# A change to a kernel

A Trainium2 kernel in raw Bass. Each change is traced through the code before it is run; then its result is given, and at the end why.

## The inputs

From the reference program:

~~~python
D_MODEL = 1024
BATCH = 1
SEQ = 512
DEPTH = 1
CHUNK = 64
N_MEM = 256
HEAD_DIM = 64
D_MIX = D_MODEL
FOX_HEADS = D_MIX // 2 // HEAD_DIM
CHK_HEADS = D_MIX // 2 // HEAD_DIM
D_FOX = FOX_HEADS * HEAD_DIM
D_CHK = CHK_HEADS * HEAD_DIM
LEFT_CHUNKS = 8
BAND = (LEFT_CHUNKS + 1) * CHUNK
MAX_REL = 128
N_REL = 2 * MAX_REL + 1
Q_BLOCK = 128
MEM_HEADS = 4
MEM_HEAD_DIM = D_MODEL // MEM_HEADS
D_FF = 4 * D_MODEL
EPS = 1e-6
D_IN = 3 * D_FOX + FOX_HEADS + 3 * D_CHK
DEPTH_2 = 2
N_MIXERS = 2
CONV_WIDTH = 31
HGRN_HEADS = 8
HGRN_DK = D_MODEL // HGRN_HEADS
HGRN_DV = D_MODEL // HGRN_HEADS
FORGET_DIM = HGRN_HEADS * HGRN_DK
D_FF_2 = 4 * D_MODEL
N_CONV_LAYERS = (DEPTH_2 + 1) // 2
N_HGRN_LAYERS = DEPTH_2 // 2
_drawn_inputs = setup_inputs
def setup_inputs(seed=0):
    out = dict(first_inputs(seed))
    for name, value in second_inputs(seed + 1).items():
        if name != "x":
            out[name + "_2"] = value
    return out
def setup_inputs(seed=0):
    import zlib
    import numpy as np
    out = dict(_drawn_inputs(seed))
    spreads = {}
    factors = {'norm1_g_2': 6.932,
     'norm2_g_2': 3.176,
     'ada_b_2': 4.649,
     'conv_dw_b_2': 25.792,
     'conv_ln_g_2': 8.0,
     'conv_ln_b_2': 45.76,
     'hgrn_lb_logits_2': 8.0,
     'hgrn_gn_g_2': 8.0}
    for name, (base, spread) in spreads.items():
        noise = np.random.default_rng([zlib.crc32(name.encode()), seed]).standard_normal(out[name].shape)
        drawn = base * np.exp(spread * noise) if base else spread * noise
        out[name] = __import__('jax').numpy.asarray(drawn.astype(out[name].dtype))
    for name, factor in factors.items():
        out[name] = (out[name] * factor).astype(out[name].dtype)
    return out
~~~

## The kernel

This version passes the check below. Parts that the changes do not touch are left out, as marked.

~~~python
import itertools
from contextlib import ExitStack
import numpy as np
import concourse.bass as bass
from concourse import mybir
F = mybir.dt.float32
FR = mybir.dt.float32r
U32 = mybir.dt.uint32
ALU = mybir.AluOpType
ACT = mybir.ActivationFunctionType
AX = mybir.AxisListType
ADD, MUL, SUB, MAX, MIN = ALU.add, ALU.mult, ALU.subtract, ALU.max, ALU.min
T = 512
KB = 8
EPS = 1e-6
NEG = -1.0e30
# ... lines 17 to 27 stand in the diff
                  ("ff_pre", 8), ("ff_post", 8), ("n1", 16), ("n2", 16), ("ada_b", 96), ("dw", 8 * TAPS),
                  ("dw_b", 8), ("ln_g", 8), ("ln_b", 8), ("lbl", 16), ("gn", 8), ("final", 8), ("c", 8)]:
# ... lines 30 to 34 left out
class Flag:
    def __init__(self, sem):
        self.sem, self.value, self.of, self.counted = sem, 0, {}, False
    def up(self, *key, by=1):
        self.value += by
        self.of[key] = self.value
        return self.sem, by
    def at(self, *key):
        return self.sem, self.of[key] if self.counted else 0
# ... lines 44 to 46 left out
    def wait_ge(self, sem, value):
        if self.e is not None and self.met.get(id(sem), 0) < value:
            self.met[id(sem)] = value
            self.e.wait_ge(sem, value)
# ... lines 51 to 53 left out
    def wait_ge(self, sem, value):
        return self
class Slots:
    def __init__(self, n):
        self.free = [(i, ()) for i in range(n)]
    def get(self):
        return self.free.pop(0)
    def put(self, i, *events):
        self.free.append((i, events))
def run(gen):
    for _ in gen:
        pass
def weave(main, side, ratio, start=0.0):
    acc = start
    for _ in main:
# ... lines 69 to 73 left out
    for _ in side:
# ... lines 75 to 106 left out
    for i, _ in enumerate(rounds):
# ... lines 108 to 112 left out
    for _ in work:
        pass
def direct(blk):
    return blk in (0, KB - 1)
def conv_first(blk):
    return 15 if blk < KB - 1 else 11
# ... lines 119 to 124 left out
class Schedule:
    def __init__(self):
# ... lines 127 to 133 stand in the diff
    def do(self, kind, **kw):
        kw["kind"] = kind
        self.items.append(kw)
    def take(self, name, k0, c0, nc_, ahead=True, keep=False):
        n = len(self.pieces)
        self.pieces.append((name, k0, c0, nc_))
        self.lows(1 if keep else 99)
        if ahead:
            self.highs(n + NSPLIT)
        if n == 0:
            self.lows()
        return n
# ... lines 146 to 165 left out
    def lows(self, most=99):
# ... lines 167 to 169 left out
    def linear(self, tag, name, k0, c0, ncols, src, ev, width=T, nc_=256, before=None, lag=False, fresh=0, hold=1, keep=False, step=2, ahead=True, between=None):
# ... lines 171 to 220 left out
        scale = norm["scale"](0)
        for half in range(2):
# ... lines 223 to 245 left out
        parts = []
# ... lines 247 to 254 left out
        self.piece_done[n] = parts[-1]["key"]
        for p in parts:
            self.lin.put(p["b"], *ev(tag, p["i"], 0, p["b"], p["key"]))
    def linear_tm(self, tag, name, k0, c0, ncols, src, ev, width=T, keep=False):
# ... lines 259 to 272 left out
    def square(self, tag, j, blk, after, last=False, by="pool", half=None):
        if last:
            s, free = self.tmps.get() if half != 1 else (self.tail[0], ())
            self.tail = (s, ("act", "sq", tag, j))
            self.do("square", tag=tag, j=j, blk=blk, s=s, after=after, free=free, add=None, half=half)
            return
        if self.nsq == 0:
            self.do("square", tag=tag, j=j, blk=blk, s=None, after=after, free=self.acc, add=None, half=None)
            self.acc = (("act", "sq", tag, j),)
        else:
            s, free = self.tmps.get() if half != 1 else (self.part[0], ())
            self.do("square", tag=tag, j=j, blk=blk, s=s, after=after, free=free, add=self.acc, by=by, half=half)
            self.to_add = dict(tag=tag, j=j, s=s, add=self.acc)
            if half == 0:
                self.part = (s, ((by, "acc", tag, j, 0),))
                return
            self.tmps.put(s, (by, "acc", tag, j))
# ... lines 290 to 308 stand in the diff
            self.do("busy", tag=tag, n=busy, b=b, after=after)
            self.lin.put(b, ("mm", "busy", tag))
            self.acc = (("mm", "busy", tag),)
    def close_half(self, tag, size, half, out=None):
        b, after = self.lin.get()
        key, tail = ("mm", "sum", tag), self.tail
        self.do("close", tag=tag, size=size, b=b, after=after, total=self.acc if half else self.part[1], tail=tail, key=key,
                rstd_free=() if half else self.rstd_free, out=out, half=half)
        self.lin.put(b, ("act", "ln", tag) if half else ("act", "ln", tag, 0))
        if half:
# ... lines 319 to 332 stand in the diff
            self.ncol += 1
        self.do("soft_max", us=us, add=add)
# ... lines 335 to 338 left out
    def pair(self, g, p, rows):
        blk, id_ = 4 * g + p, (g, p, rows[-1])
# ... lines 341 to 354 left out
        for units in heads:
            slot, free = self.lslots.get()
# ... lines 357 to 399 left out
    def pairs(self):
# ... lines 401 to 403 left out
        for g in range(2):
            for p in range(4):
# ... lines 406 to 412 left out
                    for h in (2 * p, 2 * p + 1):
                        self.do("rel_mask", h=h, sc=h % 2)
# ... lines 415 to 460 stand in the diff
        for j in range(KB):
            s, free = self.tmps.get()
            self.do("mod", tag=tag, j=j, s=s, half=half,
                    after=(*free, (*self.x_event(before, j), *(end if j >= KB - 2 else ()))))
            if j:
                self.do("mod_lo", tag=tag, j=j - 1, s=held, half=half)
                self.tmps.put(held, ("lo", tag, j - 1, *end))
            held = s
            yield
        self.do("mod_lo", tag=tag, j=KB - 1, s=held, half=half)
        self.tmps.put(held, ("lo", tag, KB - 1, *end))
        if half != 0:
            self.rstd_free = (("dve", "mod", tag, KB - 1),)
# ... lines 474 to 477 left out
        return dict(close=lambda half: self.close_half(tag, 1024, half), scale=lambda half: self.scale(tag, before, half),
                    second=second)
    def ffn(self, tag, w1, r1, w2, r2, src, scaled, ev2, between=None, norm=None):
# ... lines 481 to 499 left out
    def to_x(self, tag, gate, before, last, part=0):
        def ev(t, j, b, half=None):
# ... lines 502 to 508 left out
    def build(self):
        do = self.do
# ... lines 511 to 513 left out
        src = ("h", "mix")
# ... lines 515 to 568 left out
        def rest():
            yield from self.linear("q2", "w_in", 0, 256, 256, src, to_q(2), lag=True)
            yield from self.linear("k2", "w_in", 0, 768, 256, src, to_k(2), lag=True)
            yield from self.linear("q4", "w_in", 0, 1544, 256, src, to_q(4), lag=True)
            yield from self.linear("k4", "w_in", 0, 2056, 256, src, to_k(4), lag=True)
            yield from self.linear_tm("v1", "w_in", 0, 2568, 512, src, to_v(1))
            yield from self.linear("q6", "w_in", 0, 1800, 256, src, to_q(6), lag=True)
            for j in range(4):
                do("mem", j=j)
            yield from mem_squares()
            yield from self.linear("k6", "w_in", 0, 2312, 256, src, to_k(6), lag=True)
            yield from mem_kv()
# ... lines 581 to 586 left out
        def mem_kv():
# ... lines 588 to 595 left out
            def to_mv(t, i, c, b, key):
                do("ev_mv", lin=key, i=i, c=c, b=b)
                return (("act", "mv", i, c),)
# ... lines 599 to 607 stand in the diff
                do("mix_lo", j=j - 1, s=held)
                self.tmps.put(held, ("lo", "y", j - 1))
# ... lines 610 to 612 left out
        self.rstd_free = (("dve", "ynorm", KB - 1),)
        def to_block(tag):
            def ev(t, j, b):
                if j == KB - 1:
                    self.square(tag, j, ("bank", b), (("mm", "lin", t, j),), last=True)
                do("ev_block", tag=tag, lin=t, j=j, b=b)
                if j < KB - 1:
# ... lines 620 to 626 stand in the diff
            self.rstd_free = (("dve", "mq", j),)
            return (("dve", "mq", j),)
        queries = (self.linear("mq", "w_mq", 0, 0, 1024, ("h", "mem_pre"), to_mq,
                        before=lambda: self.close("mem_pre", 1024), fresh=4, hold=5))
# ... lines 631 to 657 left out
        for _ in range(12):
            next(queries)
        outward = self.linear("w_mo", "w_mo", 0, 0, 1024, ("h", "mo"), to_block("mem_post"), fresh=2, step=1)
        for n, _ in enumerate(stagger((munit(h, i) for h in range(4) for i in range(4)), 1)):
# ... lines 662 to 667 left out
        def to_y(q):
            def ev(t, j, b):
                do("ev_y", q=q, lin=t, j=j, b=b)
# ... lines 671 to 676 stand in the diff
            do("cond")
# ... lines 678 to 680 left out
            for ch in range(6):
# ... lines 682 to 693 left out
                do("ada_sum", ch=ch, b=b, after=after)
# ... lines 695 to 702 stand in the diff
        shifts, chain, slots, abank = Slots(2), {}, {}, {}
        def to_a(t, j, b):
            abank[t[1]] = b
            return (("dve", "u", t[1]),)
        def to_u(blk):
            def ev(t, j, b):
                s, free = self.tmps.get()
                do("ev_u", lin=t, b=b, s=s, a=abank[blk], blk=blk, after=free)
                self.tmps.put(s, ("dve", "u", blk))
                return (("act", "sig", blk),)
            return ev
        def taps_dve(blk, ks):
            for k in ks:
                if k == 0:
                    chain[blk] = self.obk.get()
                do("tap", blk=blk, k=k, o=chain[blk][0], after=chain[blk][1] if k == 0 else (), last=k == conv_first(blk) - 1)
                if k == conv_first(blk) - 1:
                    self.obk.put(chain[blk][0], ("dve", "tap", blk, k))
        def taps_pe(blk):
            b, free = self.lin.get()
            do("conv_pe", blk=blk, k0=conv_first(blk), slot=slots[blk], b=b, after=free)
            shifts.put(slots[blk], ("mm", "conv", blk))
            return b
        def conv_sum(blk, b):
            do("conv_sum", blk=blk, b=b, taps=conv_first(blk))
            self.lin.put(b, ("dve", "c", blk))
            if blk < EARLY:
# ... lines 730 to 751 stand in the diff
            mu["s"], free = self.tmps.get()
            do("ln_mean", b=mu["b"], after=after, total=self.acc, s=mu["s"], free=free)
# ... lines 754 to 800 stand in the diff
        do("conv_sum", blk=KB - 1, b=last, taps=conv_first(KB - 1))
        self.lin.put(last, ("dve", "c", KB - 1))
        do("ln_var", j=KB - 2, b=vb, after=(), first=False, last=False)
        db, free = self.lin.get()
# ... lines 805 to 812 left out
        b, after = self.lin.get()
# ... lines 814 to 817 left out
        self.acc = (("mm", "mean"),)
# ... lines 819 to 826 left out
        self.rstd_free = (("dve", "lng", KB - 1),)
# ... lines 828 to 833 left out
        src = ("h", "r1")
# ... lines 835 to 946 left out
        final = []
# ... lines 948 to 963 left out
        first = self.paced(itertools.chain(project(0), beside_scan(0)))
        for _ in range(12 + lead):
# ... lines 966 to 970 left out
        alongside((next(last) for _ in range(7)), self.paced(beside_scan(KB - 1)), [16 / 7.3 * p for p in pace])
# ... lines 972 to 1011 left out
        rb = {}
# ... lines 1013 to 1024 left out
def build_program(nc, a):
    plan = Schedule()
    with ExitStack() as ctx:
        def sem(name):
            return ctx.enter_context(nc.semaphore(name))
        def sb(stack, name, shape, dt=F):
            return stack.enter_context(nc.sbuf_tensor(name, shape, dt))
# ... lines 1032 to 1044 left out
        s_mm = Flag(sem("s_psum_ready"))
        s_whi, s_wlo, s_wlo_pool = (Flag(sem(f"s_weight_{n}")) for n in ("high", "low", "low_by_pool"))
        s_hi, s_lo = Flag(sem("s_block_high")), Flag(sem("s_block_low"))
        s_act, s_dve, s_pool = Flag(sem("s_act_tile")), Flag(sem("s_dve_tile")), Flag(sem("s_pool_tile"))
        flags = {"mm": s_mm, "act": s_act, "dve": s_dve, "pool": s_pool, "hi": s_hi, "lo": s_lo}
        LANDED = 16
        xT = sb(ctx, "xT", [128, KB, T])
# ... lines 1052 to 1056 left out
        tmp = sb(ctx, "tmp", [128, NTMP, T])
        rstd = sb(ctx, "rstd", [128, T])
        nacc = sb(ctx, "nacc", [128, T])
# ... lines 1060 to 1062 left out
        mod = sb(ctx, "mod", [128, 96])
        modA = sb(ctx, "modA", [128, 32])
        ident, ones = cst[:, 0:128], cst[:, 128:256]
        banks = [ctx.enter_context(nc.psum_tensor(f"bank{i}", [128, T], F)) for i in range(8)]
        def vc(name, j):
            return vec[:, VEC[name] + j:VEC[name] + j + 1]
# ... lines 1069 to 1077 left out
        with ExitStack() as st:
            st.enter_context(nc.sbuf_tensor("keep", [128, 26, T], F))
            mP = sb(st, "mP", [128, 2, 2, T])
        with ExitStack() as st:
            hidH = sb(st, "hidH", [128, KB, T], FR)
# ... lines 1083 to 1088 stand in the diff
            uc = sb(st, "uc", [128, KB, T + 31])
            yc = sb(st, "yc", [128, KB, T])
# ... lines 1091 to 1104 left out
        def view(t, offset, dims, p0=0, parts=None):
            base = t[:]
# ... lines 1107 to 1112 stand in the diff
        mq = [qk[:, j, :] for j in range(8)]
        ymix = [qk[:, 12 + j, :] for j in range(4)] + [vt[:, 1, j, :] for j in range(4)]
        cond = small[:, 200:208]
        lb, lo = small[:, 208:216], small[:, 216:224]
        def block(name, j):
            if name in ("ymix", "bank"):
                return ymix[j] if name == "ymix" else banks[j][:]
# ... lines 1120 to 1126 stand in the diff
            return (hidH, hidL) if src[0] == "hid" else (hH, hL)
        def piece(n):
            name, k0, c0, nc_ = plan.pieces[n]
# ... lines 1130 to 1136 left out
        def first_half(x):
            name, k0, c0, nc_ = plan.pieces[0]
# ... lines 1139 to 1159 left out
        def event(ev):
            if ev[0] == "x":
                return s_x[ev[1]], LANDED
            if ev[0] == "rows":
                return s_rows, LANDED
            return flags[ev[0]].at(*ev[1:])
# ... lines 1166 to 1182 left out
        def tensor_program(pe):
            mm = pe.e.matmul
            for it in plan.items:
                kind = it["kind"]
# ... lines 1187 to 1193 stand in the diff
                    c, end = cols(it["half"]) if it.get("half") is not None else (slice(0, it["width"]), ())
                    ready = end if it.get("split") else ()
# ... lines 1196 to 1242 left out
                elif kind == "close_rows":
# ... lines 1244 to 1246 left out
                    pe.wait_ge(*event(it["tail"][1]))
# ... lines 1248 to 1252 left out
                elif kind == "close" and it["total"] is not None:
# ... lines 1254 to 1258 left out
                    if tail is not None:
                        pe.wait_ge(*event((*tail[1], *end)))
                        m = mm(out[:, c], ones, tmp[:, tail[0], c], start=False, stop=True)
                    m.then_inc(*s_mm.up("sum", it["tag"], *end))
                elif kind == "busy":
# ... lines 1264 to 1273 stand in the diff
                    pe.wait_ge(*s_dve.at("k", blk))
                    for u in it["us"]:
                        pb, i, w, c0 = u["pb"], u["i"], u["w"], u["c0"]
# ... lines 1277 to 1279 left out
                elif kind in ("turn", "mturn"):
                    u = it["u"]
                    pe.wait_ge(*s_dve.at("div", u["id"]))
                    c0 = u.get("c0", 0)
# ... lines 1284 to 1430 left out
        def scalar_program(act):
# ... lines 1432 to 1442 left out
            for it in plan.items:
# ... lines 1444 to 1472 left out
                elif kind == "close_rows":
# ... lines 1474 to 1479 left out
                    do(out, out, ACT.Exp, scale=-0.5).then_inc(*s_act.up("row_rstd", it["tag"]))
                elif kind == "close":
                    r = rstd[:]
                    if it["tag"] == "fox":
                        r = yr[:]
                        act.wait_ge(*s_pool.at("bias", (0, 7, 3)))
# ... lines 1486 to 1488 left out
                    root = banks[it["out"][0]][:] if it["out"] else r
# ... lines 1490 to 1492 left out
                    act.wait_ge(*event((*it["key"], *end)))
                    do(r[:, c], banks[it["b"]][:, c], ACT.Ln, bias=vc("eps", 0), scale=1.0 / it["size"]).then_inc(
# ... lines 1495 to 1500 stand in the diff
                elif kind == "out" and it["by"] == "act":
                    store(act, it)
                elif kind == "out_gain":
# ... lines 1504 to 1514 stand in the diff
                    act.wait_ge(*s_act.at("row_rstd", "mix"))
                    do(vt[:, g, i, c:c + 256], banks[it["b"]][:, 0:256], ACT.Copy, scale=small[:, 224 + i:225 + i]).then_inc(
                        *s_act.up("v", g, i, c))
                elif kind == "ev_gate":
# ... lines 1519 to 1524 left out
                    do(e, e, ACT.Exp, scale=-1.0).then_inc(*s_act.up("gate", 2))
                    act.wait_ge(*s_act.at("gate", 2))
                    do(e, e, ACT.Ln, bias=1.0).then_inc(*s_act.up("gate", 3))
                elif kind == "soft_exp":
                    for u in it["us"]:
                        c = u["c"]
                        nm, rs = small[:, c + 1:c + 2], small[:, c + 2:c + 3]
                        c0 = u.get("c0", 0)
                        L = Lb[:, u["l"], c0:c0 + u["w"]]
# ... lines 1534 to 1811 left out
        def vector_program(dve):
            e = dve.e
            for it in plan.items:
# ... lines 1815 to 1849 left out
                    e.scalar_tensor_tensor(out=qk[:, it["blk"], :], in0=banks[it["b"]][:], scalar=0.125, in1=rstd[:],
                                           op0=MUL, op1=MUL).then_inc(*s_dve.up("q", it["blk"]))
# ... lines 1852 to 1856 left out
                    e.tensor_tensor(qk[:, 8 + it["blk"], :], banks[it["b"]][:], rstd[:], MUL).then_inc(
                        *s_dve.up("k", it["blk"]))
# ... lines 1859 to 1916 left out
                    e.tensor_copy(qk[:, it["blk"], :], banks[6 + it["o"]][:]).then_inc(*s_dve.up("y", it["blk"]))
# ... lines 1918 to 1924 left out
                elif kind == "ev_mk":
# ... lines 1926 to 1929 left out
                    dve.wait_ge(*s_pool.at("macc", 7))
                    e.tensor_tensor(mkv[:, j, :], banks[it["b"]][:, 0:256], mr[:, 0:256], MUL).then_inc(*s_dve.up("mk", j))
                elif kind == "mix_norm":
# ... lines 1933 to 1935 left out
                    if j < 4:
                        dve.wait_ge(*s_act.at("rstd", "fox"))
                    else:
                        dve.wait_ge(*s_act.at("rstd", "chk"))
                    dve.wait_ge(*s_dve.at("y", j))
                    e.scalar_tensor_tensor(out=tmp[:, it["s"], :], in0=qk[:, j, :], scalar=vc("mix_out", j),
                                           in1=yr[:] if j < 4 else rstd[:], op0=MUL, op1=MUL).then_inc(
                        *s_dve.up("ynorm", j))
                elif kind == "mix_lo":
# ... lines 1945 to 1950 stand in the diff
                    dve.wait_ge(*s_act.at("rstd", tag))
                    dve.wait_ge(*(s_dve.at("y", 3, j) if tag == "ff_post" else s_act.at("y", tag, j)))
                    for ev in it.get("after", ()):
                        dve.wait_ge(*event(ev))
                    e.scalar_tensor_tensor(out=y if it["z"] is None else banks[it["z"]][:], in0=y, scalar=vc(GAIN[tag], j),
                                           in1=rstd[:] if it["rb"] is None else banks[it["rb"]][:], op0=MUL,
                                           op1=MUL).then_inc(*s_dve.up("post", tag, j))
                elif kind == "post_x" and not it["pool"]:
                    tag, j = it["tag"], it["j"]
                    dve.wait_ge(*s_dve.at("post", tag, j))
                    if tag == "mix_post":
                        dve.wait_ge(s_x[j // 2], LANDED)
                    else:
                        dve.wait_ge(*event(plan.x_event("mem_post" if tag == "ff_post" else "mix_post", j)))
                    z = block(it["src"], j) if it["z"] is None else banks[it["z"]][:]
                    e.tensor_tensor(xT[:, j, :], xT[:, j, :], z, ADD).then_inc(*s_dve.up("x", tag, j))
# ... lines 1967 to 1975 left out
                    e.scalar_tensor_tensor(out=hL[:, j, :], in0=xT[:, j, :], scalar=vc(GAIN[it["nxt"]], j),
                                           in1=hH[:, j, :].bitcast(F), op0=MUL, op1=SUB).then_inc(*s_lo.up(it["nxt"], j))
# ... lines 1978 to 2229 left out
                    e.scalar_tensor_tensor(out=xT[:, j, c], in0=xT[:, j, c], scalar=vc("final", j), in1=banks[it["rb"]][:, c],
                                           op0=MUL, op1=MUL).then_inc(*s_dve.up("out", j, *end))
        def pool_program(pool):
            e = pool.e
            for it in plan.items:
# ... lines 2235 to 2246 left out
                elif kind == "square" and it["add"] is not None and it["by"] == "pool":
                    c, end = cols(it["half"])
                    pool.wait_ge(*s_act.at("sq", it["tag"], it["j"], *end))
                    for ev in it["add"]:
# ... lines 2251 to 2256 stand in the diff
                    L = Lb[:, u["l"], u["c0"]:u["c0"] + w]
                    for ev in u["lfree"]:
# ... lines 2259 to 2261 left out
                    e.tensor_tensor(L, gates(u["sc"])[:, 0:w], mstrip[:, 384 - 128 * i:512], ADD).then_inc(
                        *s_pool.up("bias", u["id"]))
                elif kind == "rel_mask":
                    pool.wait_ge(s_rel[it["sc"]], LANDED * (it["h"] // 2 + 1))
                    e.memset(cneg[0:64, it["sc"], 448:512], NEG).then_inc(*s_pool.up("rel", it["h"]))
                elif kind == "mem_square" and it["j"]:
# ... lines 2268 to 2271 left out
                    else:
                        pool.wait_ge(*s_pool.at("macc", j - 1))
# ... lines 2274 to 2313 left out
                    e.tensor_tensor(out, eye, w, MUL).then_inc(*s_pool.up("wdiag", blk))
# ... lines 2315 to 2320 left out
                        e.tensor_copy(nacc[:], yc[:, blk, :]).then_inc(*s_pool.up("mean", blk))
                    else:
                        e.tensor_tensor(nacc[:], nacc[:], yc[:, blk, :], ADD).then_inc(*s_pool.up("mean", blk))
# ... lines 2324 to 2420 left out
        k0 = conv_first(b)
# ... lines 2422 to 2425 left out
    parts = [_columns(x["g_mix_pre"][0]), bf, np.full((128, 1), EPS, f32), _columns(x["g_fox_out"][0]), _columns(x["g_chk_out"][0]),
             _columns(x["g_mix_post"][0]), _columns(x["g_mem_kv"][0]), _columns(x["g_mem_pre"][0]),
             _columns(x["g_mem_post"][0]), _columns(x["g_ff_pre"][0]), _columns(x["g_ff_post"][0]),
             _columns(x["norm1_g_2"].reshape(-1)), _columns(x["norm2_g_2"].reshape(-1)),
             _columns(x["ada_b_2"].reshape(-1)), dw, _columns(x["conv_dw_b_2"][0]), _columns(x["conv_ln_g_2"][0]),
             _columns(x["conv_ln_b_2"][0]), _columns(x["hgrn_lb_logits_2"].reshape(-1)),
# ... lines 2432 to 2466 left out
~~~

## The check

Each version is built for the chip and then run in the instruction-level simulator with its race detector on. The run must end, and the outputs must be finite and agree with the reference within bounds. A version can fail by a data race, a semaphore race, a deadlock, NaN or inf, wrong values, a read of memory that it has not written, or a refusal by the build. The simulator fills memory that was never written with NaN and refuses most reads of bytes that still belong to an earlier tile.

## Change 1, to the kernel above

~~~diff
--- before.py
+++ after.py
@@ -17,11 +17,13 @@
 NRAW, NSPLIT, NTMP = 2, 3, 5
 TAPS = 31
 QUADS = 5
-BY_POOL = (0, 2, 4, 5)
+BY_POOL = (1, 3, 5, 7)
 BUSY = 3
 EARLY = 6
+AHEAD = (0, 0, 2, 4, 6, 8, 9, 3)
 OUT_POOL = 2
-RW, RM = 1.87, 0.52
+RW, RM = 1.87, 0.62
+JOIN_BUSY = 6
 VEC = {}
 _n = 0
 for _name, _w in [("mix_pre", 8), ("bf", 1), ("eps", 1), ("mix_out", 8), ("mix_post", 8), ("mem_kv", 8), ("mem_pre", 8), ("mem_post", 8),
@@ -127,7 +129,8 @@
         self.items, self.pieces, self.piece_done = [], [], {}
         self.made, self.owed, self.due = 0, [], []
         self.lin, self.obk, self.tmps = Slots(6), Slots(2), Slots(NTMP)
-        self.acc, self.nsq, self.tail, self.direct, self.rstd_free = (), 0, None, None, ()
+        self.acc, self.nsq, self.tail, self.rstd_free = (), 0, None, ()
+        self.tails = {}
         self.ncol, self.nbusy, self.hidden = 0, 0, None
         self.to_add, self.beside = None, None
         self.build()
@@ -290,19 +293,14 @@
             self.acc = ((by, "acc", tag, j),)
         self.nsq += 1
     def close(self, tag, size, busy=0, out=None):
-        if self.direct is not None:
-            b, after, total, tail = self.direct[0], (), None, None
-            key = self.direct[1]
-            self.direct = None
-        else:
-            b, after = self.lin.get()
-            total, tail, key = self.acc, self.tail, ("mm", "sum", tag)
-            self.tail = None
-            if tail is not None:
-                self.tmps.put(tail[0], key)
+        b, after = self.lin.get()
+        total, tail, key = self.acc, self.tail, ("mm", "sum", tag)
+        self.tail = None
+        if tail is not None:
+            self.tmps.put(tail[0], key)
         self.do("close", tag=tag, size=size, b=b, after=after, total=total, tail=tail, key=key, rstd_free=self.rstd_free,
                 out=out, half=None)
-        self.lin.put(b, ("act", "ln", tag))
+        self.lin.put(b, ("act", "xsq" if tag == "ff_pre" else "ln", tag))
         self.acc, self.nsq = (key,), 0
         if busy:
             b, after = self.lin.get()
@@ -319,14 +317,6 @@
             self.tail = None
             self.tmps.put(tail[0], key)
             self.acc, self.nsq = (key,), 0
-    def square_mm(self, tag, j):
-        if j == 0:
-            self.direct_bank = self.lin.get()
-        s, free = self.tmps.get()
-        b, after = self.direct_bank
-        self.do("square_mm", tag=tag, j=j, b=b, after=after, s=s, free=free)
-        self.tmps.put(s, ("mm", "sqm", tag, j))
-        self.direct = (b, ("mm", "sqm", tag, j))
     def softmax(self, us, add):
         for u in us:
             u["c"] = 4 * (self.ncol % 16)
@@ -415,46 +405,71 @@
                 for rows in ((0, 1), (2,), (3,)):
                     yield self.pair(g, p, rows)
     def post_pre(self, tag, nxt, src):
-        if nxt is None:
-            rb, free = self.lin.get()
-            self.close(tag, 1024, busy=BUSY, out=(rb, free))
-            for j in range(KB):
-                pool = j in BY_POOL
-                z, free = (None, ()) if pool else self.lin.get()
-                self.do("post", tag=tag, src=src, j=j, rb=rb, z=z, after=free)
-                self.do("post_x", tag=tag, src=src, j=j, pool=pool, z=z)
-                if not pool:
-                    self.lin.put(z, ("dve", "x", tag, j))
-            for j in range(KB):
-                self.square_mm(tag, j)
-            self.lin.put(rb, ("dve", "post", tag, KB - 1))
-        else:
-            self.close(tag, 1024, busy=BUSY)
-            add = {}
-            for j in range(KB):
-                self.do("post", tag=tag, src=src, j=j, rb=None, z=None)
-                if j:
-                    self.do("pre_lo", tag=tag, nxt=nxt, j=j - 1)
-                self.do("post_x", tag=tag, src=src, j=j, pool=False, z=None)
-                self.do("pre_hi", tag=tag, nxt=nxt, j=j)
-                if j < 4:
-                    self.to_add = None
-                    self.square(nxt, j, ("xT", j), (self.x_event(tag, j),), by="dve")
-                    add[j + 2], self.to_add = self.to_add, None
-                if add.get(j) is not None:
-                    self.do("add_square", **add[j])
-            self.do("pre_lo", tag=tag, nxt=nxt, j=KB - 1)
-            def rest():
-                for j in range(4, KB):
-                    self.square(nxt, j, ("xT", j), (self.x_event(tag, j),))
-            self.beside = rest
+        self.close(tag, 1024, busy=BUSY)
+        add = {}
+        for j in range(KB):
+            self.do("post", tag=tag, src=src, j=j, rb=None, z=None)
+            if j:
+                self.do("pre_lo", tag=tag, nxt=nxt, j=j - 1)
+            self.do("post_x", tag=tag, src=src, j=j, pool=False, z=None)
+            self.do("pre_hi", tag=tag, nxt=nxt, j=j)
+            if j < 4:
+                self.to_add = None
+                self.square(nxt, j, ("xT", j), (self.x_event(tag, j),), by="dve")
+                add[j + 2], self.to_add = self.to_add, None
+            if add.get(j) is not None:
+                self.do("add_square", **add[j])
+        self.do("pre_lo", tag=tag, nxt=nxt, j=KB - 1)
+        def rest():
+            for j in range(4, KB):
+                self.square(nxt, j, ("xT", j), (self.x_event(tag, j),))
+        self.beside = rest
         self.rstd_free = (("dve", "post", tag, KB - 1),)
     def x_event(self, tag, j):
         pool = tag == "ff_post" and j in BY_POOL
         return ("pool" if pool else "dve", "x", tag, j)
-    def mod_norm(self, tag, before):
-        self.close(tag, 1024, busy=BUSY)
-        run(self.scale(tag, before, None))
+    def join_part(self, j):
+        for kind, key in (("cross", ("dve", "cross")), ("gsq", ("act", "gsq"))):
+            s, free = self.tmps.get() if j else (None, ())
+            self.do(kind, j=j, s=s, free=free)
+            if j == KB - 1:
+                self.tails[kind] = s
+            elif j:
+                self.tmps.put(s, ("dve" if kind == "cross" else "pool", kind + "_sum", j))
+    def join(self):
+        (by, fy), (bq, fq), (bp, fp), (rb, fr), (w, fw) = (*(self.lin.get() for _ in range(4)), self.tmps.get())
+        self.do("join", by=by, bq=bq, bp=bp, rb=rb, w=w, after=(*fy, *fq, *fp), root_free=fr, sum_free=fw, total=self.acc,
+                ty=self.tail[0], tq=self.tails["gsq"], tp=self.tails["cross"], rstd_free=self.rstd_free)
+        for s, key in ((self.tail[0], "y"), (self.tails["gsq"], "q"), (self.tails["cross"], "p")):
+            self.tmps.put(s, ("mm", "join", key))
+        self.lin.put(by, ("act", "ln", "ff_post"))
+        self.lin.put(bq, ("dve", "join", 0))
+        self.lin.put(bp, ("dve", "join", 1))
+        self.tail, self.nsq = None, 0
+        b, after = self.lin.get()
+        self.do("busy", tag="join", n=JOIN_BUSY, b=b, after=after, x=True)
+        self.lin.put(b, ("mm", "busy", "join"))
+        self.acc = (("mm", "join", "y"),)
+        def post(j):
+            if j < KB:
+                self.do("post", tag="ff_post", src="yff", j=j, rb=rb, z=None)
+        def add(j):
+            if j < KB:
+                self.do("post_x", tag="ff_post", src="yff", j=j, pool=j in BY_POOL, z=None)
+        for j in range(2):
+            post(j)
+            add(j)
+        for j in range(KB):
+            s, free = self.tmps.get()
+            self.do("mod", tag="c1", j=j, s=s, half=None, after=(*free, self.x_event("ff_post", j)))
+            post(j + 2)
+            self.do("mod_lo", tag="c1", j=j, s=s, half=None)
+            self.tmps.put(s, ("lo", "c1", j))
+            add(j + 2)
+            if j == 2:
+                self.tmps.put(w, ("act", "ln", "c1"))
+        self.lin.put(rb, ("dve", "post", "ff_post", KB - 1))
+        self.rstd_free = (("dve", "mod", "c1", KB - 1),)
     def scale(self, tag, before, half):
         end = (0,) if half == 0 else ()
         held = None
@@ -599,9 +614,10 @@
             yield from self.linear_tm("mv", "w_mv", 0, 0, 1024, ("h", "mem"), to_mv, width=256)
             yield from self.linear("mk", "w_mk", 0, 0, 1024, ("h", "mem"), to_mk, width=256, lag=True)
         alongside(stagger(self.pairs(), 2, second=True), rest(), [RW])
-        self.close("chk", 512, busy=BUSY)
         held = None
         for j in range(KB):
+            if j == 2:
+                self.close("chk", 512)
             s, free = self.tmps.get()
             do("mix_norm", j=j, s=s, after=free)
             if j:
@@ -620,7 +636,7 @@
                     self.square(tag, j, ("ymix", j), (("act", "y", tag, j),))
                 return (("act", "y", tag, j),)
             return ev
-        run(self.linear("w_out", "w_out", 0, 0, 1024, ("h", "y"), to_block("mix_post"), fresh=2))
+        run(self.linear("w_out", "w_out", 0, 0, 1024, ("h", "y"), to_block("mix_post"), fresh=4))
         self.post_pre("mix_post", "mem_pre", "ymix")
         def to_mq(t, j, b):
             do("ev_mq", lin=t, j=j, b=b)
@@ -671,6 +687,7 @@
                 who = "act" if q == 0 else "dve"
                 if q == 3:
                     self.square("ff_post", j, ("yff", j), ((who, "y", q, j),), last=j == KB - 1)
+                    self.join_part(j)
                 return ((who, "y", q, j),)
             return ev
         def ada():
@@ -695,8 +712,7 @@
                 self.lin.put(b, ("act", "arow", ch))
                 yield
         run(weave(self.ffn("ff_pre", "w_ff1", 0, "w_ff2", 0, ("h", "ff_pre"), True, to_y), ada(), RM, start=-12.0))
-        self.post_pre("ff_post", None, "yff")
-        self.mod_norm("c1", "ff_post")
+        self.join()
         do("ada_mod", ch=5)
         src = ("h", "c1")
         do("pads")
@@ -730,22 +746,28 @@
                 do("mean", blk=blk, after=self.acc)
                 self.acc = (("pool", "mean", blk),)
         def both():
-            ns = [self.take("conv_in", 0, c, 128, ahead=c == 0) for c in (0, 1024)]
+            ns = [self.take("conv_in", 0, c, 256, ahead=c == 0) for c in (0, 1024)]
             parts = []
-            for n, t in zip(ns, "ag"):
-                b, free = self.lin.get()
-                parts.append(dict(n=n, m=0, b=b, after=free, key=("lin", (t, 0), 0), j=0))
+            for blk in range(2):
+                for n, t in zip(ns, "ag"):
+                    b, free = self.lin.get()
+                    parts.append(dict(n=n, m=128 * blk, b=b, after=free, key=("lin", (t, blk), 0), j=0))
             for k in range(0, KB, 2):
-                do("lin", nc=128, src=src, width=T, parts=parts, ks=(k, k + 1))
+                do("lin", nc=256, src=src, width=T, parts=parts, ks=(k, k + 1))
                 if k == 2:
                     self.lows()
             for n in ns:
-                self.piece_done[n] = parts[1]["key"]
-            for p, ev in zip(parts, (to_a, to_u(0))):
+                self.piece_done[n] = parts[-1]["key"]
+            for p, ev in zip(parts, (to_a, to_u(0), to_a, to_u(1))):
                 self.lin.put(p["b"], *ev(p["key"][1], 0, p["b"]))
             self.highs(ns[1] + NSPLIT)
-            do("shift_first", blk=0, slot=slots[0], after=())
             self.lows()
+        def copies(blk, free):
+            if direct(blk):
+                do("shift_first", blk=blk, slot=slots[blk], after=free)
+            else:
+                do("park", blk=blk)
+            do("shift", blk=blk, slot=slots[blk], after=free)
         mu = {}
         def mean():
             mu["b"], after = self.lin.get()
@@ -754,47 +776,46 @@
             for j in range(EARLY):
                 do("ln_centre", j=j, **mu)
             self.tmps.put(mu["s"], ("pool", "cen", EARLY - 1))
-        for blk in range(KB):
+        def diagonal(blk):
             slots[blk], free = shifts.get()
+            do("wdiag", blk=blk, k0=conv_first(blk), slot=slots[blk], after=free)
+            return free
+        frees = [diagonal(blk) for blk in range(2)]
+        both()
+        for blk in range(2):
+            copies(blk, frees[blk])
+        taps_dve(0, range(conv_first(0)))
+        sums = {}
+        for blk in range(2, KB):
             final = blk == KB - 1
-            if blk:
-                run(self.linear(("a", blk), "conv_in", 0, 128 * blk, 128, src, to_a, nc_=128, keep=final))
-                do("wdiag", blk=blk, k0=conv_first(blk), slot=slots[blk], after=free)
-                if final:
-                    mean()
-                    for j in range(3):
-                        do("ln_square", j=j)
-                    owed, self.owed = self.owed, []
-                run(self.linear(("g", blk), "conv_in", 0, 1024 + 128 * blk, 128, src, to_u(blk), nc_=128,
-                                keep=final, ahead=not final))
-            else:
-                do("wdiag", blk=blk, k0=conv_first(blk), slot=slots[blk], after=free)
-                both()
-            if not direct(blk):
-                do("park", blk=blk)
+            run(self.linear(("a", blk), "conv_in", 0, 128 * blk, 128, src, to_a, nc_=128, keep=final))
             if final:
-                do("shift_first", blk=blk, slot=slots[blk], after=free)
-            do("shift", blk=blk, slot=slots[blk], after=free)
+                mean()
+                for j in range(3):
+                    do("ln_square", j=j)
+                owed, self.owed = self.owed, []
+            run(self.linear(("g", blk), "conv_in", 0, 1024 + 128 * blk, 128, src, to_u(blk), nc_=128, keep=final,
+                            ahead=not final))
+            for j in (0, 1) if blk == 2 else (blk - 1,):
+                sums[j] = taps_pe(j)
+            copies(blk, diagonal(blk))
             if final:
                 for j in range(3, EARLY):
                     do("ln_square", j=j)
                 self.owed = owed
                 self.highs(len(self.pieces) - 1 + NSPLIT)
-            if blk:
-                b = taps_pe(blk - 1)
-            early = 5 if blk < KB - 1 else 3
-            taps_dve(blk, range(early))
-            if blk:
-                conv_sum(blk - 1, b)
-            if blk < KB - 1:
-                taps_dve(blk, range(early, conv_first(blk)))
+            if blk == 2:
+                conv_sum(0, sums[0])
+            taps_dve(blk - 1, range(AHEAD[blk - 1], conv_first(blk - 1)))
+            conv_sum(blk - 1, sums[blk - 1])
+            taps_dve(blk, range(AHEAD[blk]))
         self.lows()
         do("ln_centre", j=KB - 2, **mu)
         do("ln_square", j=KB - 2)
         vb, vfree = self.lin.get()
         for j in range(EARLY):
             do("ln_var", j=j, b=vb, after=vfree, first=j == 0, last=False)
-        taps_dve(KB - 1, range(3, conv_first(KB - 1)))
+        taps_dve(KB - 1, range(AHEAD[KB - 1], conv_first(KB - 1)))
         last = taps_pe(KB - 1)
         do("ln_centre", j=KB - 1, **mu)
         self.lin.put(mu["b"], ("dve", "cen", KB - 1))
@@ -1083,6 +1104,7 @@
             hidL = sb(st, "hidL", [128, KB, T], FR)
             yff = sb(st, "yff", [128, KB, T])
             araw = sb(st, "araw", [128, 2, 2048])
+            xsq = sb(st, "xsq", [128, T])
             aacc = sb(st, "aacc", [128, 2048])
             arow = sb(st, "arow", [128, 512])
         with ExitStack() as st:
@@ -1107,6 +1129,7 @@
             step, n = base.ap[0]
             return bass.AP(tensor=base.tensor, offset=offset + p0 * step, ap=[[step, parts or n], *dims])
         yr = mstrip
+        psum, qsum = araw[:, 0, 0:T], araw[:, 0, T:2 * T]
         memx = [qk[:, 8 + j, :].rearrange("p (b t) -> p b t", b=2) for j in range(4)]
         mkv = qk[:, 8:12, :].rearrange("p a (b t) -> p (a b) t", b=2)
         mvv = vt[:, 0, :, :].rearrange("p a t -> p (a t)").rearrange("p (m n) -> p m n", m=2)
@@ -1120,7 +1143,7 @@
             return {"xT": xT, "qk": qk, "yff": yff}[name][:, j, :]
         def by_pool(n):
             name, k0, c0, nc_ = plan.pieces[n]
-            return name == "conv_in" or name == "conv_out" and c0 < 512
+            return name == "conv_in" and nc_ == 128 or name == "conv_out" and c0 < 512
         def low(n):
             return s_wlo_pool if by_pool(n) else s_wlo
         def operand(src):
@@ -1187,7 +1210,7 @@
                 for ev in it.get("after", ()) if kind in ("scores", "turn", "mscores", "mturn", "mvalues", "close",
                                                           "close_rows", "busy", "mem_close", "ada_sum",
                                                           "conv_pe", "ln_mean", "ln_rest", "diag", "level",
-                                                          "turn_keys", "states", "hout", "hsum", "square_mm") else ():
+                                                          "turn_keys", "states", "hout", "hsum", "join") else ():
                     pe.wait_ge(*event(ev))
                 if kind == "lin":
                     nc_, src = it["nc"], it["src"]
@@ -1264,10 +1287,21 @@
                     for i in range(it["n"]):
                         m = mm(banks[it["b"]][:], ones, xT[:, 0, :] if it.get("x") else nacc[:], start=True, stop=True)
                     m.then_inc(*s_mm.up("busy", it["tag"]))
-                elif kind == "square_mm":
-                    pe.wait_ge(*s_act.at("sqm", it["tag"], it["j"]))
-                    mm(banks[it["b"]][:], ones, tmp[:, it["s"], :], start=it["j"] == 0, stop=it["j"] == KB - 1).then_inc(
-                        *s_mm.up("sqm", it["tag"], it["j"]))
+                elif kind == "join":
+                    by, bq, bp = (banks[it[x]][:] for x in ("by", "bq", "bp"))
+                    for ev in it["total"]:
+                        pe.wait_ge(*event(ev))
+                    mm(by, ones, nacc[:], start=True, stop=False)
+                    pe.wait_ge(*s_dve.at("cross_sum", KB - 2))
+                    mm(bp, ones, psum, start=True, stop=False)
+                    pe.wait_ge(*s_act.at("sq", "ff_post", KB - 1))
+                    mm(by, ones, tmp[:, it["ty"], :], start=False, stop=True).then_inc(*s_mm.up("join", "y"))
+                    pe.wait_ge(*s_pool.at("gsq_sum", KB - 2))
+                    mm(bq, ones, qsum, start=True, stop=False)
+                    pe.wait_ge(*s_act.at("gsq", KB - 1))
+                    mm(bq, ones, tmp[:, it["tq"], :], start=False, stop=True).then_inc(*s_mm.up("join", "q"))
+                    pe.wait_ge(*s_dve.at("cross", KB - 1))
+                    mm(bp, ones, tmp[:, it["tp"], :], start=False, stop=True).then_inc(*s_mm.up("join", "p"))
                 elif kind == "scores":
                     blk = it["blk"]
                     pe.wait_ge(*s_dve.at("q", blk))
@@ -1495,6 +1529,9 @@
                         *s_act.up("ln", it["tag"], *end))
                     act.wait_ge(*s_act.at("ln", it["tag"], *end))
                     do(root[:, c], r[:, c], ACT.Exp, scale=-0.5).then_inc(*s_act.up("rstd", it["tag"], *end))
+                    if it["tag"] == "ff_pre":
+                        act.wait_ge(*event(plan.x_event("mem_post", KB - 1)))
+                        do(xsq[:], banks[it["b"]][:], ACT.Copy).then_inc(*s_act.up("xsq", it["tag"]))
                     if it["tag"] == "final":
                         act.wait_ge(*s_act.at("rstd", "final", *end))
                         do(r[:, c], r[:, c], ACT.Exp, scale=-0.5).then_inc(*s_act.up("rstd_sb", "final", *end))
@@ -1504,11 +1541,31 @@
                     j = it["j"]
                     act.wait_ge(*s_act.at("sq", "m2x", j))
                     do(xT[:, j, :], xT[:, j, :], ACT.Copy, scale=vc("final", j)).then_inc(*s_act.up("out_gain", j))
-                elif kind == "square_mm":
+                elif kind == "gsq":
+                    j = it["j"]
                     for ev in it["free"]:
                         act.wait_ge(*event(ev))
-                    act.wait_ge(*event(plan.x_event(it["tag"], it["j"])))
-                    do(tmp[:, it["s"], :], xT[:, it["j"], :], ACT.Square).then_inc(*s_act.up("sqm", it["tag"], it["j"]))
+                    act.wait_ge(*s_dve.at("y", 3, j))
+                    if j == 0:
+                        act.wait_ge(*s_dve.at("ada", 5, KB - 1, 1))
+                    do(tmp[:, it["s"], :] if j else qsum, yff[:, j, :], ACT.Square, scale=vc("ff_post", j)).then_inc(
+                        *s_act.up("gsq", j))
+                elif kind == "join":
+                    for ev in it["rstd_free"]:
+                        act.wait_ge(*event(ev))
+                    act.wait_ge(*s_mm.at("join", "y"))
+                    do(rstd[:], banks[it["by"]][:], ACT.Ln, bias=vc("eps", 0), scale=1.0 / 1024).then_inc(
+                        *s_act.up("ln", "ff_post"))
+                    for ev in it["root_free"]:
+                        act.wait_ge(*event(ev))
+                    act.wait_ge(*s_act.at("ln", "ff_post"))
+                    do(banks[it["rb"]][:], rstd[:], ACT.Exp, scale=-0.5).then_inc(*s_act.up("rstd", "ff_post"))
+                    act.wait_ge(*s_act.at("rstd", "ff_post"))
+                    act.wait_ge(*s_dve.at("join", 4))
+                    do(rstd[:], tmp[:, it["w"], :], ACT.Ln, bias=vc("eps", 0), scale=1.0 / 1024).then_inc(
+                        *s_act.up("ln", "c1"))
+                    act.wait_ge(*s_act.at("ln", "c1"))
+                    do(rstd[:], rstd[:], ACT.Exp, scale=-0.5).then_inc(*s_act.up("rstd", "c1"))
                 elif kind == "ev_v":
                     g, i, c = it["g"], it["i"], it["c"]
                     act.wait_ge(*s_mm.at(*it["lin"]))
@@ -1945,6 +2002,38 @@
                     j = it["j"]
                     dve.wait_ge(*s_hi.at("y", j))
                     e.tensor_tensor(hL[:, j, :], tmp[:, it["s"], :], hH[:, j, :].bitcast(F), SUB).then_inc(*s_lo.up("y", j))
+                elif kind == "cross":
+                    j = it["j"]
+                    for ev in it["free"]:
+                        dve.wait_ge(*event(ev))
+                    dve.wait_ge(*s_dve.at("y", 3, j))
+                    dve.wait_ge(*event(plan.x_event("mem_post", j)))
+                    if j == 0:
+                        dve.wait_ge(*s_dve.at("ada", 5, KB - 1, 1))
+                    out = tmp[:, it["s"], :] if j else psum
+                    e.scalar_tensor_tensor(out=out, in0=yff[:, j, :], scalar=vc("ff_post", j), in1=xT[:, j, :],
+                                           op0=MUL, op1=MUL).then_inc(*s_dve.up("cross", j))
+                    if 0 < j < KB - 1:
+                        dve.wait_ge(*s_dve.at("cross", j))
+                        e.tensor_tensor(psum, psum, out, ADD).then_inc(*s_dve.up("cross_sum", j))
+                elif kind == "join":
+                    w, root = tmp[:, it["w"], :], banks[it["rb"]][:]
+                    for ev in it["sum_free"]:
+                        dve.wait_ge(*event(ev))
+                    dve.wait_ge(*s_act.at("rstd", "ff_post"))
+                    dve.wait_ge(*s_mm.at("join", "q"))
+                    e.tensor_tensor(w, banks[it["bq"]][:], root, MUL).then_inc(*s_dve.up("join", 0))
+                    dve.wait_ge(*s_mm.at("join", "p"))
+                    dve.wait_ge(*s_dve.at("join", 0))
+                    e.scalar_tensor_tensor(out=w, in0=banks[it["bp"]][:], scalar=2.0, in1=w, op0=MUL, op1=ADD).then_inc(
+                        *s_dve.up("join", 1))
+                    dve.wait_ge(*s_dve.at("join", 1))
+                    e.tensor_tensor(w, w, root, MUL).then_inc(*s_dve.up("join", 2))
+                    dve.wait_ge(*s_dve.at("join", 2))
+                    dve.wait_ge(*s_act.at("xsq", "ff_pre"))
+                    e.tensor_tensor(w, w, xsq[:], ADD).then_inc(*s_dve.up("join", 3))
+                    dve.wait_ge(*s_dve.at("join", 3))
+                    e.tensor_scalar(w, w, 0.0, None, MAX).then_inc(*s_dve.up("join", 4))
                 elif kind == "post":
                     tag, j = it["tag"], it["j"]
                     y = block(it["src"], j)
@@ -2251,6 +2340,14 @@
                         pool.wait_ge(*event(ev))
                     e.tensor_tensor(nacc[:, c], nacc[:, c], tmp[:, it["s"], c], ADD).then_inc(
                         *s_pool.up("acc", it["tag"], it["j"], *end))
+                elif kind == "gsq" and 0 < it["j"] < KB - 1:
+                    j = it["j"]
+                    pool.wait_ge(*s_act.at("gsq", j))
+                    if j == 1:
+                        pool.wait_ge(*s_act.at("gsq", 0))
+                    else:
+                        pool.wait_ge(*s_pool.at("gsq_sum", j - 1))
+                    e.tensor_tensor(qsum, qsum, tmp[:, it["s"], :], ADD).then_inc(*s_pool.up("gsq_sum", j))
                 elif kind == "bias" and it["u"]["g"] == 0:
                     u = it["u"]
                     i, w = u["i"], u["w"]
~~~

### Trace

1. Hunks, in order.
- Constants: `BY_POOL` becomes (1, 3, 5, 7), `AHEAD` and `JOIN_BUSY = 6` appear, and `RM` rises to 0.62.
- Schedule: the `direct` path and `square_mm` go. `close` hands the ff_pre bank back on `("act","xsq",tag)`.
- `post_pre` keeps only its `nxt` branch. `mod_norm` goes. `join_part` and `join` arrive, taking lin banks by, bq, bp, rb, a busy bank and tmp slot w.
- The chk close moves to j == 2 of the mix loop and loses its busy matmuls. w_out gets `fresh=4`.
- `to_y` for q == 3 calls `join_part`. `self.join()` replaces two calls.
- Convolution: blocks 0 and 1 share a 256-column pair, and taps are split by `AHEAD`.
- SBUF: `xsq` [128, 512] is new. `psum` and `qsum` are views of `araw[:, 0, :]`.
- `by_pool` excludes the 256-column conv_in pieces.
- PE: `join`. ScalarE: `xsq`, `gsq`, `join`. VectorE: `cross`, `join`. Pool: the `gsq` sum.

2. Algebra of the join. With x' = x + r·g·y, the sum of squares is X + 2rP + r²Q. VectorE forms Q·root, then `scalar=2.0 ... op0=MUL, op1=ADD` gives 2P + Q·root, then multiplies by root and adds `xsq`. `ones` is the same reducer as in the other closes. The formula is right, and MAX with 0 guards the Ln.

3. Is `xsq` the sum of squares of the proper x? It copies `banks[it["b"]]` of the ff_pre close, whose squares are of xT after mem_post. The bank is put back on the `xsq` event, so its next writer follows the copy. `act.wait_ge(*event(plan.x_event("mem_post", KB - 1)))` holds the write until mem_post is complete. VectorE waits `s_act.at("xsq", "ff_pre")` before reading. Closed.

4. Do `psum` and `qsum` collide with the ada data in araw? Both first writers (cross 0 and gsq 0) wait `s_dve.at("ada", 5, KB - 1, 1)`. VectorE's own wait would hang if that ada item stood later in its stream. The weave starts at -12 and advances by 0.62 per main step, faster than before. The exact yield counts are in omitted lines, so no hang is shown.

5. The running sums. Trip j=0: cross 0 writes psum, gsq 0 writes qsum. Trip j=1: cross writes tmp, VectorE waits `cross` 1, adds and signals `cross_sum` 1. Pool waits gsq 1 and gsq 0, adds, and signals `gsq_sum` 1. Trip j=4: VectorE's wait on `cross` 4 is on a cumulative counter and so covers `cross_sum` 3; Pool waits `gsq_sum` 3. Trip j=7: no add, and the tmps go directly to PE. PE waits `cross_sum` 6, `gsq_sum` 6, `gsq` 7 and `cross` 7. Every contribution enters once.

6. Tmp slots. Three tails are held at j=7 and w makes four of `NTMP` = 5. The tails are put before the mod loop, which takes one slot per trip. None runs out. Their put events are the PE join reads, so reuse is ordered. Lin: four banks taken, three put back, then one for busy, out of six. That also fits.

7. Do posts overwrite yff while ScalarE still reads it? Post 0 follows VectorE's join items. Join 0 waited `s_mm.at("join","q")`, and PE had waited `gsq` 7 before that matmul. The square reads lie before `join y`. Closed.

8. Operands of join 0: `e.tensor_tensor(w, banks[it["bq"]][:], root, MUL)` with `root = banks[it["rb"]][:]`. Both tensor inputs are PSUM. The Trainium skill, in the PSUM page, says a VectorE instruction may take at most one tensor input from PSUM, and that a second is read as zeros with no error. By that rule Q·root becomes 0 and the r²Q term is lost from the c1 variance. This is a real fault on the chip. Whether the builder refuses it, or the simulator follows the zeros, is not shown.

9. The busy matmuls of the join. The schedule gives `self.do("busy", tag="join", n=JOIN_BUSY, b=b, after=after, x=True)`. PE executes `mm(banks[it["b"]][:], ones, xT[:, 0, :] if it.get("x") else nacc[:], ...)`, so six times it reads xT[:, 0, :]. It is issued after `join p`. Who writes xT[:, 0, :] next? `post(0)` and `add(0)` follow at once, and 0 is not in `BY_POOL`, so VectorE executes `e.tensor_tensor(xT[:, j, :], xT[:, j, :], z, ADD)` with j = 0.

10. Does any wait put that write behind the six reads? Post_x 0 waits `s_dve.at("post", "ff_post", 0)` and the mem_post x event. Post 0 waits `s_act.at("rstd", "ff_post")`, and `y` 3, 0; its `after` is empty. ScalarE's rstd stands on `s_mm.at("join", "y")`. VectorE's join waits on PE reach `join q` and `join p`, both before busy. `("mm","busy","join")` is recorded only in the lin slot's put, for a later bank user, and `self.acc` is `("mm","join","y")`. No chain leads from busy to post_x 0. Since PE and VectorE are separate instruction streams joined only by semaphores, the read and write are unordered.

11. Could timing hide it? After `join p` VectorE has join 1 to 4 and post 0 before the write, each over 512 elements. PE has six fp32 matmuls of 512 columns in the same interval. Nothing makes PE finish first. The former schedule's busy in this place used `nacc` through `close`, so this read of xT is new here.

12. Pool side: post_x 1, 3, 5, 7 touch other xT blocks, and `mod` waits `x_event("ff_post", j)`, which names pool for those j. Wdiag 0 and 1 come after pool's post_x 7 in Pool's stream; its handler's waits are omitted.

13. Convolution. Parts are ordered a0, g0, a1, g1, with m = 0, 0, 128, 128, and the evictions follow that order. `abank[blk]` is set before `to_u(blk)`. Two shift slots are taken by diagonals 0 and 1; at blk 2 `taps_pe(0)` and `taps_pe(1)` put both before `diagonal(2)`. Taps: block 1 starts at `AHEAD[1]` = 0. Block 2 does 0–1 and then 2–14. Block 7 does 0–2 and then 3–10. Each tap occurs once. Chain slots: block b's last tap puts its slot before block b+1 starts. Closed.

14. Weighing. The unordered pair of step 10 exists on every schedule: PE's busy reads of xT block 0 against VectorE's ff_post add. The two-PSUM operand of step 8 is a second fault, and it would come first if the builder tests it, or give wrong values otherwise. The forecast is a data race reported on xT[:, 0, :], with a build refusal as the main alternative.

Verdict before the run: it fails with a data race (chance of passing: 17 in 100).

### Result

The version was refused by the build.

~~~text
AssertionError: tensor_tensor: in0 and in1 cannot both be in PSUM; an instruction reads at most one non-scalar input from PSUM (copy one to SBUF first)
  line 2560, in kernel: build_program(nc, aps)
  line 2499, in build_program: @block_.vector
  line 2501, in _: vector_program(Lane(eng))
  line 2025, in vector_program: e.tensor_tensor(w, banks[it["bq"]][:], root, MUL).then_inc(*s_dve.up("join", 0))
~~~

## Trying a fix

Step 8 found it: the refused `tensor_tensor` of line 2025, `join` 0, takes `banks[it["bq"]]` and `root` both from PSUM. A VectorE copy of `root` into `w` supplies the SBUF input. The patch also closes steps 9 and 10's busy race, which the refusal hid.

~~~diff
--- before.py
+++ after.py
@@ -448,7 +448,7 @@
         self.tail, self.nsq = None, 0
         b, after = self.lin.get()
-        self.do("busy", tag="join", n=JOIN_BUSY, b=b, after=after, x=True)
+        self.do("busy", tag="join", n=JOIN_BUSY, b=b, after=after)
         self.lin.put(b, ("mm", "busy", "join"))
-        self.acc = (("mm", "join", "y"),)
+        self.acc = (("mm", "busy", "join"),)
         def post(j):
             if j < KB:
@@ -2022,6 +2022,8 @@
                         dve.wait_ge(*event(ev))
                     dve.wait_ge(*s_act.at("rstd", "ff_post"))
+                    e.tensor_copy(w, root).then_inc(*s_dve.up("join", "root"))
                     dve.wait_ge(*s_mm.at("join", "q"))
-                    e.tensor_tensor(w, banks[it["bq"]][:], root, MUL).then_inc(*s_dve.up("join", 0))
+                    dve.wait_ge(*s_dve.at("join", "root"))
+                    e.tensor_tensor(w, banks[it["bq"]][:], w, MUL).then_inc(*s_dve.up("join", 0))
                     dve.wait_ge(*s_mm.at("join", "p"))
                     dve.wait_ge(*s_dve.at("join", 0))
~~~

`join` 0 now reads one PSUM bank and `w`; the later join steps already read only one. The copy follows `sum_free` and the `rstd` wait, and needs no new slot. The busy matmuls read `nacc`, whose next writer waits for `busy`, so xT block 0 is free for `post_x`. What remains open are left-out lines: the place of ada item 5 against `cross` 0, and the handlers of the new convolution order. Chance of passing: 62 in 100.

The patched version passed the check.

The run confirms that the build accepts `join` 0 with one PSUM input; the patched version was not run on a chip. The copy cures the refusal and adds one VectorE instruction. Of the later join steps, `join` 1 and 2 read one PSUM input each, and `join` 3 and 4 read none, so "already read only one" is not exact. The `busy` hunk was not tested alone, so the race is not proven by a run. It gives block 0's `mean`, the next writer of `nacc`, the busy event as its `after`; the lines of Pool's `mean` handler that would wait on it are left out. A wait on `("mm", "busy", "join")` before `post_x` 0 is another place to mend.

## Why change 1 failed

The Trainium skill's PSUM page allows a VectorE instruction at most one tensor input from PSUM. Before the change, `post` met this limit: it paired the root's bank with `y` in SBUF. For the second fault the rule is that a TensorE read and a later VectorE write of the same bytes need a semaphore chain; the earlier busy matmuls after `close` read `nacc`, and `self.acc` named the busy event.

On a chip. The build refuses this version, so no program exists and nothing reaches a chip.

The trace in hindsight. Step 8 reached the exact instruction and the rule, then ended with "Whether the builder refuses it, or the simulator follows the zeros, is not shown". Step 14 ranked the race of step 10 above it. That ordering was wrong. The check counts "a refusal by the build" as a failure, and the build comes before any run in which a race could be seen.

Step 10's reading of the semaphores holds: nothing printed orders the six `xT[:, 0, :]` reads before `post_x` 0. No run showed that race, since the failing version was not built. The patched version lacks it: it drops `x=True`, so the busy matmuls read `nacc`, and `self.acc` becomes `("mm", "busy", "join")`, which guards the next writer that takes `self.acc`.

To carry over. When a change adds or alters a VectorE instruction with two tensor inputs, resolve each to its memory, through aliases such as `root`, and count the PSUM ones; pointer scalars do not count. Two break the rule, and for `tensor_tensor` the build refuses them, which is to be ranked ahead of any race found in the same change.
